# A change to a kernel

A Trainium2 kernel in Tile. Each change is traced through the code before it is run; then its result is given, and at the end why.

## The inputs

From the reference program:

~~~python
D_MODEL = 1024
BATCH = 1
SEQ = 512
DEPTH = 1
CHUNK = 64
D_MIX = 2 * D_MODEL
SSD_WIDTH = D_MIX // 2
SSD_HEAD_DIM = 64
SSD_HEADS = SSD_WIDTH // SSD_HEAD_DIM
SSD_GROUPS = 2
SSD_HPG = SSD_HEADS // SSD_GROUPS
SSD_STATE = 128
SSD_CONV = 4
SSD_CONV_CH = SSD_WIDTH + 2 * SSD_GROUPS * SSD_STATE
SC_WIDTH = D_MIX - SSD_WIDTH
SC_GROUP_DIM = 64
SC_GROUPS = SC_WIDTH // SC_GROUP_DIM
SC_CONV = 3
IN_COLS = SSD_WIDTH + SSD_CONV_CH + SSD_HEADS + 3 * SC_WIDTH
N_EXPERT_GROUPS = 4
EXPERTS_PER_GROUP = 8
N_EXPERTS = N_EXPERT_GROUPS * EXPERTS_PER_GROUP
TOP_K_IN_GROUP = 2
D_FF_EXPERT = D_MODEL // 2
EXPERT_BLOCK = 128
EPS = 1e-6
GRID_W = 64
CTX_LEN = 256
ATT_HEADS = 16
ATT_KV_HEADS = 4
ATT_HEAD_DIM = 64
ATT_GROUP = ATT_HEADS // ATT_KV_HEADS
WINDOW = 128
ATT_BLOCK = 128
ROPE_BASE = 10000.0
ATT_SCALE = ATT_HEAD_DIM ** -0.5
ML_HEADS = 4
ML_QK_DIM = 128
ML_V_DIM = 256
ML_CHUNK = 128
D_FF = 2816
CONV_W = 3
NEG_INF = -1e30
ATT_Q_W = ATT_HEADS * ATT_HEAD_DIM
def setup_inputs(seed=0):
    out = dict(first_inputs(seed))
    for name, value in second_inputs(seed + 1).items():
        if name != "x":
            out[name + "_2"] = value
    return out
def setup_inputs(seed=0):
    import zlib
    import numpy as np
    out = dict(_drawn_inputs(seed))
    spreads = {}
    factors = {'ssd_conv_b': 3.81,
     'ssd_norm': 2.984,
     'final_norm': 2.77,
     'ctx_2': 3.579,
     'b_mod_2': 2.816,
     'norm1_w_2': 8.0,
     'q_norm_w_2': 8.0,
     'k_norm_w_2': 8.0,
     'attn_sink_2': 8.0,
     'ml_norm_w_2': 49.777,
     'norm2_w_2': 8.0,
     'conv_b_2': 8.0}
    for name, (base, spread) in spreads.items():
        noise = np.random.default_rng([zlib.crc32(name.encode()), seed]).standard_normal(out[name].shape)
        drawn = base * np.exp(spread * noise) if base else spread * noise
        out[name] = jnp.asarray(drawn.astype(out[name].dtype))
    for name, factor in factors.items():
        out[name] = (out[name] * factor).astype(out[name].dtype)
    return out
~~~

## The kernel

This version passes the check below. Parts that the changes do not touch are left out, as marked.

~~~python
from collections import deque
from contextlib import ExitStack
from itertools import chain, cycle, islice
import numpy as np
import concourse.bass as bass
import concourse.tile as tile
from concourse import mybir
from concourse.bass import ds
from concourse._compat import with_exitstack
F32 = mybir.dt.float32
F32R = mybir.dt.float32r
BF16 = mybir.dt.bfloat16
# ... lines 13 to 16 left out
PSUM = bass.MemoryType.PSUM
DRAM = bass.MemoryType.DRAM
EPS = 1e-6
P = 128
T = 512
D = 1024
NT = 4
KD = 8
def _cols(v):
    return np.ascontiguousarray(np.asarray(v, np.float32).reshape(-1, P).T)
class Pack:
    def __init__(self):
        self.at = {}
        self.n = 0
    def add(self, name, n):
        self.at[name] = (self.n, n)
        self.n += n
    def __getitem__(self, name):
        o, n = self.at[name]
        return slice(o, o + n)
# ... lines 37 to 45 left out
for _n, _w in (("ident", 128), ("tri", 128), ("ones", 128), ("hid", 16), ("gsum", 32),
# ... lines 47 to 51 left out
ROWS = 36
# ... lines 53 to 55 left out
CL = 256
NSLOT = 64
def host_consts():
    c = np.zeros((P, CS.n), np.float32)
    c[:, CS["ident"]] = np.eye(P)
# ... lines 61 to 92 left out
    def tile(self, shape, dt, tag="", name=None, **kw):
        if tag in self.rows:
            return self.rows[tag][0:shape[0], 0:shape[1]]
        return self.pool.tile(shape, dt, tag=tag, name=name, **kw)
class K:
    def __init__(self, ctx, tc, a, stop=None, start=None):
        self.ctx, self.tc, self.nc, self.a, self.stop, self.start = ctx, tc, tc.nc, a, stop, start
    def split(self, hi, lo, src, eng=None):
        nc = self.nc
        nc.scalar.activation(hi, src, AF.Copy)
# ... lines 103 to 120 left out
    def transpose_split(self, src, tt, hi, lo, nk=KD, pool=None):
        nc = self.nc
        pool, tag = pool or (self.aux, "ax")
        for g in range(nk // 4):
            ps = pool.tile([P, 4, P], F32, tag=tag, name="tps")
            for j in range(4):
                k = g * 4 + j
                nc.tensor.transpose(ps[:, j, :], src[:, k * P:(k + 1) * P], self.ident)
            h = hi[:, g * 4:g * 4 + 4, tt * P:(tt + 1) * P]
            nc.scalar.activation(h, ps, AF.Copy)
# ... lines 131 to 137 left out
    def pool(self, name, bufs=1, side="right"):
# ... lines 139 to 148 left out
    def dense(self, parts, mode, evac, cols=512, nt=NT, tick=None, eng=None):
# ... lines 150 to 152 left out
        ps = [self.mm.tile([P, 512], F32, tag="mm", name=f"mm{i}") for i in range(nb)]
# ... lines 154 to 183 left out
    def run(self):
        self.setup()
        if self.start == "C":
# ... lines 187 to 194 left out
            self.ctx_keys(None)
# ... lines 196 to 202 left out
        else:
            self.phase_a()
            if self.stop == "A":
                self.dump_x()
                self.aux.release()
                self.mm.release()
# ... lines 209 to 213 left out
            if self.stop == "B":
                self.dump_x()
                self.aux.release()
                self.mm.release()
                self.kvp.release()
                self.ringa.release()
                self.xpool.release()
                return
        self.phase_c()
    def setup(self):
        nc, tc, a, ctx = self.nc, self.tc, self.a, self.ctx
        self.const = ctx.enter_context(tc.tile_pool(name="const", bufs=1, side="left"))
        self.ring = ctx.enter_context(tc.tile_pool(name="ring", bufs=3, side="left"))
        self.dram = ctx.enter_context(tc.tile_pool(name="dram", bufs=1, space=DRAM))
        self.mm = self.psum("mm", 4)
        self.aux = self.psum("aux", 4)
        self.mst = self.const.tile([P, 8, 257], F32, name="ml_state")
        self.mcf = self.const.tile([ROWS, 1], F32, name="ml_m")
        self.xpool = self.pool("xp", side="left")
        self.x = self.xpool.tile([P, NT, D], F32, name="x_res")
        self.pv = self.const.tile([P, PV.n], F32, name="pv")
        nc.scalar.dma_start(self.pv, a["pv"])
        for t in range(NT):
            nc.sync.dma_start(self.x[:, t, :], a["x"][0, t * P:(t + 1) * P, :])
        self.ringa = self.pool("ringa", bufs=2, side="left")
        self.set_rings([(self.ring, 3), (self.ringa, 2)])
        self.wide = self.pool("wide")
        self.cst = self.const.tile([P, CS.n], F32, name="cst")
        nc.scalar.dma_start(self.cst, a["cst"])
        self.ident = self.cst[:, CS["ident"]]
        self.tri = self.cst[:, CS["tri"]]
        self.ones = self.cst[:, CS["ones"]]
        self.rw = self.const.tile([P, RW.n], F32, name="rw")
        nc.scalar.dma_start(self.rw, bass.AP(tensor=a["rw"].tensor, offset=a["rw"].offset,
                                             ap=[[0, P], [1, RW.n]]))
        self.mhalf = self.const.tile([P, 8], F32, name="mhalf")
        nc.vector.memset(self.mhalf, -0.5)
        self.rsel = self.const.tile([GR, ROWS], F32R, name="rsel")
        nc.vector.tensor_copy(self.rsel, self.cst[0:GR, CS["rsel"]])
        self.mod = self.dram.tile([2, 6 * D], F32, name="mod")
        self.xd = self.dram.tile([T, D], F32, name="x_spill")
        self.ad = self.dram.tile([2, P, 8, T], F32R, name="att_spill")
        self.yd = self.dram.tile([P, 8, T], F32, name="y_spill")
        self.mod_at = 0
    def mod_steps(self, n):
        for _ in range(n):
            if self.mod_at < 24:
                self.mod_step(self.mod_at)
                self.mod_at += 1
    def mod_step(self, i):
        nc, a = self.nc, self.a
        wm, bm = a["w_mod_2"][0], a["b_mod_2"]
        g, k = divmod(i, KD)
        if i == 0:
            mp = self.const
            cc = self.pv[:, PV["cc"]]
            th = mp.tile([P, 16], F32, name="cth")
            nc.scalar.activation(th, cc, AF.Tanh, scale=0.5)
            sc = mp.tile([P, 16], F32, name="csilu")
            nc.vector.scalar_tensor_tensor(sc, th, 1.0, cc, op0=ALU.add, op1=ALU.mult)
            self.cw = mp.tile([P, KD, 2, 16], F32, name="cw")
            nc.vector.tensor_scalar(self.cw.rearrange("p k r m -> p (k r) m"),
                                    sc[:, :, None].to_broadcast([P, 16, 16]), 0.5, None, op0=ALU.mult)
        if k == 0:
            self.mod_bt = self.bt_pool.tile([P, 512], F32, tag="bt", name="bt")
            for j in range(4):
                o = g * 2048 + j * 512
                nc.scalar.dma_start(self.mod_bt[32 * j:32 * j + 32, :],
                                    bass.AP(tensor=bm.tensor, offset=bm.offset + o, ap=[[0, 32], [1, 512]]))
            self.mod_ps = self.aux.tile([P, 512], F32, tag="ax", name="pmod")
        ps = self.mod_ps
        w = self.load_w(wm[P * k:P * k + P, g * 2048:g * 2048 + 2048], 1, 2048)
        for j in range(4):
            nc.tensor.matmul(ps[32 * j:32 * j + 32, :], self.cw[:, k].rearrange("p r m -> p (r m)"),
                             w[:, 0, j * 512:j * 512 + 512], start=(k == 0), stop=(k == 7),
                             skip_group_check=True)
        if k == KD - 1:
            mt = self.mod_bt
            nc.vector.tensor_add(mt, ps, mt)
            for j in range(4):
# ... lines 294 to 300 stand in the diff
        cx = self.pool("ctxp", side="left")
        self.bt_pool = cx
        bp = self.pool("b_act")
        rt = self.pool("b_rt")
        for _ in self.ctx_in:
            pass
        self.route(bp, rt)
        self.ctx_keys(None)
        self.mod_steps(4)
        rt.release()
        cx.release()
        self.wsp.release()
        wk = self.pool("b_wk", bufs=1)
        ringl = self.pool("ringl", bufs=2, side="left")
        self.set_rings([(ringm, 2), (self.ring, 3), (self.ringa, 2), (ringl, 2)])
        self.loads = self.expert_loads()
        self.ahead = deque()
        self.prefetch(9)
        gp = self.pool("b_gates")
        rows = RowTiles(gp, self.mst[:, 2:8], ("gic", "gfc", "gna", "gl1", "lp_sg", "lp_qg"))
        gates = chain(self.ctx_keys_norm(rows), self.ctx_gates(rows))
        def one():
            next(gates, None)
        def over():
            for _ in gates:
                pass
            gp.release()
            self.prefetch(9)
            op = self.pool("ovfl")
            self.overflow(op, wk)
            op.release()
            self.ringr = self.pool("ringr", bufs=1)
            self.add_ring(self.ringr)
        def norms():
            self.fn = self.mst[:, 2:8].rearrange("p a b -> p (a b)")[:, 0:D]
            fn = a["final_norm"]
            nc.scalar.dma_start(self.fn, bass.AP(tensor=fn.tensor, offset=fn.offset, ap=[[0, P], [1, D]]))
            self.mod_cols(wk)
        self.experts(bp, wk, ({**{i: one for i in range(1, 8)}, 11: norms}, {8: over}))
        self.ringr.release()
        ringl.release()
        ringm.release()
        wk.release()
        bp.release()
        self.wide.release()
        self.set_rings([(self.ring, 3), (self.ringa, 2)])
    def prefetch(self, n):
        self.ahead.extend(self.load_w(src) for src in islice(self.loads, n))
    def expert_w(self):
        if not self.ahead:
            self.prefetch(1)
        return self.ahead.popleft()
    def expert_loads(self):
        a = self.a
        wg, wu, wd = a["w_gate"][0], a["w_up"][0], a["w_down"][0]
        for e0 in range(0, 32, 2):
            for src in (wg, wu):
                for h in range(2):
                    for i in range(2):
                        yield src[e0 + i][h * 512:h * 512 + 512]
            for dh in range(2):
                for i in range(2):
                    yield wd[e0 + i][:, dh * 512:dh * 512 + 512]
    def kvc_alloc(self):
        self.kvp = self.pool("kvc", side="left")
        self.kc = [self.kvp.tile([P, 4, CL], F32R, name=f"kc{i}") for i in range(2)]
        self.vc = self.kvp.tile([P, 2, 256], F32, name="vc")
        self.hc = [self.kvp.tile([P, KD, CL], F32R, name=f"hcT{i}") for i in range(2)]
        self.ck = self.mst[:, 0:2, 0:256]
        self.cew = self.kvp.tile([P, 2, 8], F32, name="c_ew")
        self.cbc = self.kvp.tile([P, 8, 4], F32, name="c_bc")
    def route(self, bp, rt):
        nc, tc, a = self.nc, self.tc, self.a
        E = 32
        iota = self.cst[:, CS["iota"]]
        riota = self.cst[:, CS["riota"]]
        g, wr = self.route_in
        tris = rt.tile([P, P], BF16, name="tris", bufs=1)
        nc.vector.tensor_sub(tris, self.tri, self.ident)
        oneb = rt.tile([P, P], BF16, name="oneb", bufs=1)
        nc.vector.tensor_copy(oneb, self.ones)
# ... lines 382 to 387 stand in the diff
            hn = hns[t // 2][:, t % 2, :]
            ss = self.xss[:, 0, t:t + 1]
            nc.vector.tensor_add(ss, ss, self.xss[:, 1, t:t + 1])
            last[0] = self.inv_rms(ss, ss, 1.0 / D)
            last[1] = nc.vector.scalar_tensor_tensor(hn, self.x[:, t, :], ss, g, op0=ALU.mult, op1=ALU.mult)
            return hn
        def logits(t, hn):
            hT = hTs[:, :, t % 2 * P:t % 2 * P + P]
            for q in range(2):
                ps = self.aux.tile([P, 4, P], F32, tag="ax", name="tps")
                for j in range(4):
                    k = q * 4 + j
                    nc.tensor.transpose(ps[:, j, :], hn[:, k * P:(k + 1) * P], self.ident)
                if q == 0:
                    nc.vector.tensor_copy(hT[:, 4 * q:4 * q + 4, :], ps)
# ... lines 403 to 411 stand in the diff
        for t in range(NT):
            logits(t, hn[t])
# ... lines 414 to 426 stand in the diff
            p = bp if tag in ("posm", "ov", "gsel") else rt
            return p.tile([P] + shape, F32, tag="r_" + tag, name=tag, bufs=1)
        def first_max(v, n, tag):
            m = new([NT, 1], tag + "m")
            nc.vector.tensor_reduce(m, v, op=ALU.max, axis=AX.X)
            eq = new([NT, n], tag + "q")
            nc.vector.tensor_tensor(eq, v, m.to_broadcast([P, NT, n]), op=ALU.is_equal)
            nc.vector.tensor_mul(eq, eq, riota[:, None, :n].to_broadcast([P, NT, n]))
            i = new([NT, 1], tag + "i")
            nc.vector.tensor_reduce(i, eq, op=ALU.max, axis=AX.X)
            nc.vector.tensor_tensor(eq, riota[:, None, :n].to_broadcast([P, NT, n]),
                                    i.to_broadcast([P, NT, n]), op=ALU.is_equal)
            return m, i, eq
        gm, gi, goh = first_max(gl, 4, "g")
        ge = new([NT, 4], "ge")
        nc.vector.tensor_sub(ge, gl, gm.to_broadcast([P, NT, 4]))
        nc.scalar.activation(ge, ge, AF.Exp)
        gw = new([NT, 1], "gw")
        nc.vector.tensor_reduce(gw, ge, op=ALU.add, axis=AX.X)
        es = new([NT, 8], "es")
        em = new([NT, 4, 8], "em")
        nc.vector.tensor_mul(em, el, goh[:, :, :, None].to_broadcast([P, NT, 4, 8]))
        nc.vector.tensor_reduce(es, em.rearrange("p t g e -> p t e g"), op=ALU.add, axis=AX.X)
        m1, i1, oh1 = first_max(es, 8, "e1")
        nc.vector.scalar_tensor_tensor(es, oh1, -3.0e38, es, op0=ALU.mult, op1=ALU.add)
        m2, i2, oh2 = first_max(es, 8, "e2")
        d = new([NT, 1], "d")
        nc.vector.tensor_sub(d, m2, m1)
        nc.scalar.activation(d, d, AF.Exp)
        den = new([NT, 1], "den")
        nc.vector.scalar_tensor_tensor(den, d, 1.0, gw, op0=ALU.add, op1=ALU.mult)
        self.gate = new([NT, 2], "gate")
        nc.vector.reciprocal(self.gate[:, :, 0:1], den)
        nc.vector.tensor_mul(self.gate[:, :, 1:2], self.gate[:, :, 0:1], d)
        sel2 = new([2, NT, 4, 8], "sel2")
        for j, oh in enumerate((oh1, oh2)):
            nc.vector.tensor_mul(sel2[:, j], goh[:, :, :, None].to_broadcast([P, NT, 4, 8]),
                                 oh[:, :, None, :].to_broadcast([P, NT, 4, 8]))
        sel2 = sel2.rearrange("p j t g e -> p j t (g e)")
        sel = new([NT, E], "sel")
        nc.vector.tensor_add(sel, sel2[:, 0], sel2[:, 1])
        selb = rt.tile([P, NT, E], BF16, name="selb", bufs=1)
        nc.vector.tensor_copy(selb, sel)
        pp = self.aux.tile([P, NT + 1, E], F32, tag="ax", name="ppos")
        for t in range(NT + 1):
            for u in range(min(t + 1, NT)):
                nc.tensor.matmul(pp[:, t, :], tris if u == t else oneb, selb[:, u, :], start=(u == 0),
                                 stop=(u == min(t, NT - 1)))
        pos = new([NT + 1, E], "pos")
        nc.vector.tensor_copy(pos, pp)
        cnt = pos[:, NT, :]
        posm = new([NT, E], "posm")
        nc.vector.scalar_tensor_tensor(posm, pos[:, 0:NT, :], 1.0, sel, op0=ALU.add, op1=ALU.mult)
        nc.vector.tensor_scalar(posm, posm, -1.0, None, op0=ALU.add)
        self.posm = posm
        nb = new([E], "nb")
        nc.vector.tensor_scalar(nb, cnt, float(NSLOT), None, op0=ALU.is_gt)
        for k in range(2, T // NSLOT):
            nc.vector.scalar_tensor_tensor(nb, cnt, float(NSLOT * k), nb, op0=ALU.is_gt, op1=ALU.add)
        ov = new([2, E], "ov")
        src = nb
        for i, s in enumerate((1, 2, 4, 8, 16)):
            dst = new([E], f"cs{i}")
            nc.vector.tensor_copy(dst[:, 0:s], src[:, 0:s])
            nc.vector.tensor_add(dst[:, s:], src[:, s:], src[:, :E - s])
            src = dst
        nc.vector.tensor_copy(ov[:, 1], src)
        nc.vector.tensor_sub(ov[:, 0], src, nb)
        self.ov = ov
        self.nov = bp.tile([1, 1], I32, name="nov")
        nc.vector.tensor_copy(self.nov, src[0:1, E - 1:E])
        gs = new([NT, E], "gsel")
        g2 = new([NT, E], "g2")
        nc.vector.tensor_mul(gs, sel2[:, 0], self.gate[:, :, 0:1].to_broadcast([P, NT, E]))
        nc.vector.tensor_mul(g2, sel2[:, 1], self.gate[:, :, 1:2].to_broadcast([P, NT, E]))
        nc.vector.tensor_add(gs, gs, g2)
        self.gsel = gs
        self.gshl = bp.tile([P, NT, E, 2], F32R, name="gshl")
        nc.vector.tensor_copy(self.gshl[:, :, :, 0], gs)
        nc.vector.tensor_sub(self.gshl[:, :, :, 1], gs, self.gshl[:, :, :, 0].bitcast(F32))
    def overflow(self, op, wk):
        nc, tc, a = self.nc, self.tc, self.a
        E, S = 32, NSLOT
# ... lines 510 to 513 left out
        with tc.If(nov > 0), tc.For_i(0, nov, 1) as b:
# ... lines 515 to 535 left out
            pt = new([NT, E], "pt")
            pb = new([NT, 2], "pb")
            ib = i1[:, None, :].to_broadcast([P, NT, E])
            nc.vector.scalar_tensor_tensor(pt, self.posm, 1.0, ib, op0=ALU.add, op1=ALU.mult)
            nc.vector.tensor_reduce(pb[:, :, 0:1], pt, op=ALU.add, axis=AX.X)
            nc.vector.tensor_scalar(pb[:, :, 0:1], pb[:, :, 0:1], r[:, 1:2], None, op0=ALU.add)
            nc.vector.tensor_mul(pt, self.gsel, ib)
            nc.vector.tensor_reduce(pb[:, :, 1:2], pt, op=ALU.add, axis=AX.X)
# ... lines 544 to 551 left out
            for wsrc in (wg, wu):
                ps = self.mm.tile([P, 512], F32, tag="mm", name="opgu")
# ... lines 554 to 562 left out
            hT = self.ffn_mid(wk, pgu[0], pgu[1], S)
            py = [self.mm.tile([P, 512], F32, tag="mm", name=f"opy{i}") for i in range(2)]
            for f in range(4):
# ... lines 566 to 568 left out
                for dh in range(2):
                    nc.tensor.matmul(py[dh][0:S, :], hT[:, f, 0:S], w[:, dh, :], start=(f == 0),
# ... lines 571 to 574 left out
            pt2 = self.aux.tile([P, NT, P], F32, tag="ax", name="oST")
            for t in range(NT):
                nc.tensor.transpose(pt2[0:S, t, :], Sg[:, t, :], self.ident)
            ST = new([NT, P], "oST")[0:S]
            nc.vector.tensor_copy(ST, pt2[0:S])
            for t in range(NT):
                for dh in range(2):
                    dc = slice(dh * 512, dh * 512 + 512)
                    po = self.mm.tile([P, 512], F32, tag="mm", name="opo")
# ... lines 584 to 586 left out
    def ffn_mid(self, wk, pg, pu, np_):
# ... lines 588 to 593 left out
        pt = self.aux.tile([P, 4, P], F32, tag="ax", name="phT")
        for f in range(4):
            nc.tensor.transpose(pt[:, f, :np_], sg[:np_, f * P:(f + 1) * P], self.ident[:np_, :np_])
        hT = wk.tile([P, 4, P], F32, tag="hT", name="hT", bufs=2)
        nc.scalar.activation(hT[:, :, :np_], pt[:, :, :np_], AF.Copy)
        return hT
    def gather(self, xg, S, n):
        nc = self.nc
        for q in range(KD // 2):
            px = self.aux.tile([P, 2, n], F32, tag="ax", name="pxg")
# ... lines 604 to 609 left out
            nc.scalar.activation(xg[:, 2 * q:2 * q + 2, :], px, AF.Copy)
# ... lines 611 to 618 left out
    def take_back(self, wk, S, ST, grp):
        nc = self.nc
        gs = wk.tile([P, 2], F32, tag="gs", name="gs")
        for pr in range(2):
            sc = slice(pr * P, pr * P + P)
            pt = self.aux.tile([P, NT, P], F32, tag="ax", name="pST")
            for t in range(NT):
                nc.tensor.transpose(pt[:, t, :], S[:, t, sc].bitcast(F32), self.ident)
            nc.scalar.activation(ST[:, pr, :], pt.rearrange("p t c -> p (t c)"), AF.Copy)
            pg = self.aux.tile([P, 4], F32, tag="ax", name="pgs")
# ... lines 629 to 637 left out
    def experts(self, bp, wk, extra):
        nc = self.nc
        SST = self.wide.tile([P, 2 * D], F32R, tag="cva", name="SST")
        S = SST[:, 0:D].rearrange("p (t c) -> p t c", t=NT)
        ST = SST[:, D:2 * D].rearrange("p (r c) -> p r c", r=2)
        xg = self.wide.tile([P, KD, 4 * NSLOT], F32, tag="u", name="xg")
        for grp in range(8):
            self.dispatch(S, xg, grp)
            for pr in range(2):
# ... lines 647 to 650 left out
                for _ in range(2):
                    ps = self.mm.tile([P, 512], F32, tag="mm", name="pgu")
# ... lines 653 to 656 left out
                    for k in range(KD):
                        for i in range(2):
                            c = (pr * 2 + i) * NSLOT
                            nc.tensor.matmul(ps[64 * i:64 * i + 64, :], xg[:, k, c:c + NSLOT],
                                             ws[i][k // 4][:, k % 4, :], start=(k == 0), stop=(k == KD - 1),
                                             skip_group_check=True)
# ... lines 663 to 665 left out
                hT = self.ffn_mid(wk, pgu[0], pgu[1], P)
                if 2 * grp + pr in extra[0]:
                    extra[0][2 * grp + pr]()
                for dh in range(2):
                    dc = slice(dh * 512, dh * 512 + 512)
                    ws = [self.expert_w() for i in range(2)]
                    py = self.mm.tile([P, 512], F32, tag="mm", name="pyd")
                    for f in range(4):
                        for i in range(2):
                            nc.tensor.matmul(py[64 * i:64 * i + 64, :], hT[:, f, 64 * i:64 * i + 64],
                                             ws[i][:, f, :], start=(f == 0), stop=(f == 3),
                                             skip_group_check=True)
                    g1 = gs[:, pr:pr + 1]
                    nc.scalar.activation(yh[:, dc], py, AF.Copy, scale=g1)
                    nc.vector.scalar_tensor_tensor(yl[:, dc], py, g1, yh[:, dc].bitcast(F32),
                                                   op0=ALU.mult, op1=ALU.subtract)
                for t in range(NT):
                    for dh in range(2):
                        dc = slice(dh * 512, dh * 512 + 512)
                        po = self.aux.tile([P, 512], F32, tag="ax", name="pcomb")
# ... lines 686 to 705 left out
    def phase_a_body(self, act, wk):
# ... lines 707 to 749 left out
        psd = self.aux.tile([P, T], F32, tag="ax", name="psd")
# ... lines 751 to 766 left out
        for half in range(2):
            u = self.wide.tile([P, 4, T], F32, tag="u", name="u")
            cv = self.wide.tile([P, 4, T], F32, tag=("cva", "cvb")[half], name="cv")
            def ev_c(i, ps):
                nc.scalar.activation(u[:, i, :], ps, AF.Copy)
# ... lines 772 to 778 left out
            stat = self.aux.tile([P, T], F32, tag="ax", name="stat")
# ... lines 780 to 801 left out
            for i in range(4):
                pb = self.aux.tile([P, T], F32, tag="ax", name="pb")
# ... lines 804 to 812 left out
        for g in range(2):
            pz = self.aux.tile([P, T], F32, tag="ax", name="pz")
# ... lines 815 to 841 left out
        for dh in range(2):
# ... lines 843 to 847 left out
            dcol = slice(dh * 512, dh * 512 + 512)
# ... lines 849 to 873 left out
    def headnorm_rope(self, wk, src, nh, rope, t):
# ... lines 875 to 882 left out
        for h in range(2):
            a, b = slice(32 * h, 32 * h + 32), slice(32 - 32 * h, 64 - 32 * h)
# ... lines 885 to 890 left out
    def k_stack(self, wk, kr, dst, cols, bufs=1):
        nc = self.nc
        for pr in range(2):
# ... lines 894 to 896 left out
            nc.scalar.activation(ks[:, :, 0], src, AF.Copy)
            nc.vector.tensor_sub(ks[:, :, 1], src, ks[:, :, 0].bitcast(F32))
            pt = self.aux.tile([P, 2, 2, P], F32, tag="ax", name="pks")
            for h in range(2):
                for j in range(2):
                    nc.tensor.transpose(pt[:, h, j, :],
                                        ks[:, h, j].rearrange("p r d -> p (r d)").bitcast(F32), self.ident)
            for j in range(2):
                nc.scalar.activation(dst[j][:, 2 * pr:2 * pr + 2, cols], pt[:, :, j, :], AF.Copy)
    def gate_rows(self, wk, rp, hi, lo, n, tag, tags=("gwp", "gwh", "gwl")):
# ... lines 907 to 910 left out
        ps = self.aux.tile([P, 512], F32, tag="ax", name="pgr")
        for k0 in range(0, KD, 4):
            ks = slice(k0, k0 + 4)
# ... lines 914 to 937 left out
    def ml_rows(self, rp, gi, gf, n, init, tag):
# ... lines 939 to 945 left out
        for d in range(2):
            r = slice(32 * d, 32 * d + 4)
            def v(ap):
                return ap[:, ::-1] if d else ap
            for c in range(n // P):
                cs = slice(c * P, c * P + P)
# ... lines 952 to 961 left out
    def ml_prev(self, rp, mo, nc_, init, tag):
# ... lines 963 to 965 left out
        f, g = slice(0, 4), slice(32, 36)
# ... lines 967 to 977 left out
    def u_cols(self, rp, u, n, tag):
        nc = self.nc
        k = n // P
        pt = self.aux.tile([P, k, ROWS], F32, tag="ax", name="pu")
        for c in range(k):
            nc.tensor.transpose(pt[:, c, :], u[:, c * P:c * P + P], self.ident[0:ROWS, 0:ROWS])
        uc = rp.tile([P, k, ROWS], F32, tag="uc" + tag, name="uc")
        nc.vector.tensor_copy(uc, pt)
# ... lines 986 to 990 left out
    def mod_cols(self, pool):
# ... lines 992 to 997 left out
        ps = self.aux.tile([P, 32], F32, tag="ax", name="pmc")
        nc.tensor.transpose(ps, rows, self.ident[0:32, 0:32])
# ... lines 1000 to 1003 left out
    def norm_mod(self, pool, src, i, t, hi, lo):
# ... lines 1005 to 1011 left out
        nc.scalar.activation(hn, src, AF.Copy, scale=r)
        yield
        y = pool.tile([P, KD, P], F32, tag="y", name="y", bufs=2)
        tc = slice(t * P, t * P + P)
        for g in range(2):
            ps = self.aux.tile([P, 4, P], F32, tag="ax", name="tps")
            for j in range(4):
                k = 4 * g + j
                nc.tensor.transpose(ps[:, j, :], hn[:, k * P:(k + 1) * P], self.ident)
# ... lines 1021 to 1026 left out
            gs = slice(4 * g, 4 * g + 4)
            self.split(hi[:, gs, tc], lo[:, gs, tc], y[:, gs, :])
    def ctx_norm(self):
# ... lines 1030 to 1049 left out
        g, wr = rin[:, 0:D], rin[:, D:D + KD * 36].rearrange("p (k c) -> p k c", k=KD)
        nf = a["norm_ffn"]
        nc.sync.dma_start(g, bass.AP(tensor=nf.tensor, offset=nf.offset, ap=[[0, P], [1, D]]))
        nc.sync.dma_start(wr, a["wr"].rearrange("(k p) c -> p k c", p=P))
        self.route_in = g, wr
    def ctx_transpose(self):
        for t in range(2):
            self.transpose_split(self.hcn[:, t, :], t, self.hc[0], self.hc[1], pool=(self.mm, "mm"))
# ... lines 1058 to 1060 left out
    def ctx_keys(self, tick):
        nc = self.nc
        def ev(t, ps):
            nc.scalar.activation(self.ck[:, t, :], ps[:, 0:256], AF.Copy)
            nc.scalar.activation(self.vc[:, t, :], ps[:, 256:512], AF.Copy)
        self.ctx_dense(AK, ev, tick, self.nc.gpsimd)
    def ctx_keys_norm(self, cx):
        for t in range(2):
# ... lines 1069 to 1071 left out
            self.k_stack(cx, kr, self.kc, slice(t * P, t * P + P))
    def ctx_gates(self, cx):
# ... lines 1074 to 1092 left out
        pb = self.aux.tile([P, 8, 4], F32, tag="ax", name="pml")
# ... lines 1094 to 1107 left out
    def ctx_state(self, cx, tick):
# ... lines 1109 to 1112 left out
        def ev_k(t, ps):
            nc.scalar.activation(mk[:, t, :], ps, AF.Copy, scale=float(P) ** -0.5)
        self.ctx_dense(MK, ev_k, tick)
        for hf in range(2):
            def ev_v(t, ps):
                nc.scalar.activation(mv[:, t, 2 * hf:2 * hf + 2, 0:256], ps.rearrange("p (h v) -> p h v", h=2),
                                     AF.Copy)
            self.ctx_dense(MV + 512 * hf, ev_v, tick)
        for i in range(2):
            for d in range(2):
                c = i if d == 0 else 1 - i
                for h in range(4):
# ... lines 1125 to 1128 left out
                    ps = self.aux.tile([P, 257], F32, tag="ax", name="pst")
                    nc.tensor.matmul(ps, kw, mv[:, c, h, :], start=True, stop=True)
                    C = self.mst[:, j, :]
                    if i == 0:
                        nc.scalar.activation(C, ps, AF.Copy)
# ... lines 1134 to 1137 left out
    def phase_c(self):
# ... lines 1139 to 1143 left out
        pt = self.pool("c_tmp", bufs=2)
        cx = self.pool("ctx2", side="left")
        self.wsp = self.pool("wspx", bufs=2, side="left")
        norms = self.c_norms(pt, hi, lo)
# ... lines 1148 to 1152 left out
        pt.release()
# ... lines 1154 to 1157 left out
    def c_norms(self, pt, hi, lo):
        nc = self.nc
        for t in range(NT):
            xn = pt.tile([P, D], F32, tag="xn", name="xn")
            self.rms_rows(pt, self.x[:, t, :], self.fn, xn, True)
            yield
            nc.gpsimd.dma_start(self.xd[t * P:t * P + P, :], xn)
            yield from self.norm_mod(pt, xn, 0, t, hi, lo)
            yield
    def att_stage(self, ph, hi, lo, w):
# ... lines 1168 to 1180 left out
        nc.vector.tensor_copy(idr, self.ident)
# ... lines 1182 to 1187 left out
        def rope_tables(wr, name):
            cw = pa.tile([P, NT, 64], F32, name="cw" + name)
            sw = pa.tile([P, NT, 64], F32, name="sw" + name)
            for h in range(2):
                x, y = slice(32 * h, 32 * h + 32), slice(32 - 32 * h, 64 - 32 * h)
                nc.vector.tensor_mul(cw[:, :, x], cos, wr[:, None, x].to_broadcast([P, NT, 32]))
                nc.vector.scalar_tensor_tensor(sw[:, :, x], sin, -1.0 if h == 0 else 1.0,
                                               wr[:, None, y].to_broadcast([P, NT, 32]), op0=ALU.mult,
# ... lines 1196 to 1218 left out
        def ev_kv(raw, t, ps):
            nc.scalar.activation(raw[:, 0:256], ps[:, 0:256], AF.Copy)
            nc.scalar.activation(v[:, t, :], ps[:, 256:512], AF.Copy)
        def ev_q(raw, t, ps):
            nc.scalar.activation(raw, ps, AF.Copy)
        def keys(raw):
            for t in range(NT):
                kr = self.headnorm_rope(wk, raw[t][:, 0:256], 4, kt, t)
                self.k_stack(wk, kr, kst, slice(t * P, t * P + P), 2)
                yield
        def queries(raw, qst):
            for t in range(NT):
                for hf in range(2):
# ... lines 1232 to 1234 left out
                    nc.scalar.activation(qs[:, :, 0, :], q3, AF.Copy)
                    nc.vector.tensor_sub(qs[:, :, 1, :], q3, qs[:, :, 0, :].bitcast(F32))
                    pq = self.tile_tr("pqs")
                    for h in range(4):
                        nc.tensor.transpose(pq[:, h, :],
                                            qs[:, h].rearrange("p r d -> p (r d)").bitcast(F32), self.ident)
                    nc.scalar.activation(qst[:, 4 * hf:4 * hf + 4, t * P:t * P + P], pq, AF.Copy)
                    yield
        def attend(pr, qst, queries):
            self.aux.release()
            self.mm.release()
            sps = self.psum("scores", 3)
            self.mm = self.psum("att", 2)
            self.tr = self.mm, "mm"
# ... lines 1249 to 1265 left out
            self.mm.release()
            sps.release()
            self.mm = self.psum("mm", 4)
            self.aux = self.psum("aux", 4)
            self.tr = self.aux, "ax"
        def to_T(dst, scale):
            def ev(i, ps):
                nc.scalar.activation(dst[:, i, :], ps, AF.Copy, scale=scale)
            return ev
        self.tr = self.aux, "ax"
# ... lines 1276 to 1291 left out
    def att_scores(self, wk, sps, kst, mask, idr, nsink, u):
# ... lines 1293 to 1296 left out
        ms = slice(P if qb == 0 else 0, 2 * P if qb == NT - 1 else 3 * P)
# ... lines 1298 to 1301 left out
        def head(i):
            kv, h = u.heads[i][0], h0[i]
            ps = sps.tile([P, 8, P], F32, tag="sc", name="psc").rearrange("p j s -> p (j s)")
            pl, pc = ps[:, a:4 * P], ps[:, 4 * P:4 * P + CL]
            nc.tensor.matmul(pl, u.qs[i], kst[0][:, kv, c0 * P:c0 * P + n], start=True, stop=False)
            nc.tensor.matmul(pc, u.qs[i], kst[0][:, kv, T:T + CL], start=True, stop=False)
            nc.tensor.matmul(pl, u.qs[i], kst[1][:, kv, c0 * P:c0 * P + n], start=False, stop=False)
            nc.tensor.matmul(pc, u.qs[i], kst[1][:, kv, T:T + CL], start=False, stop=True)
            nc.tensor.matmul(pl, idr, mask[:, ms], start=False, stop=True)
# ... lines 1311 to 1324 left out
            for k in range(4):
                pk = u.p[k][:, :n + CL]
                if k < 2:
                    nc.scalar.activation(pk, pk, AF.Copy, scale=r[:, k:k + 1])
# ... lines 1329 to 1331 left out
    def att_values(self, wk, v, u):
# ... lines 1333 to 1335 left out
        def block(s):
            pt = self.mm.tile([P, 4, P], F32, tag="mm", name="ppt")
            for i in range(4):
                nc.tensor.transpose(pt[:, i, :], u.p[i][:, s * P:(s + 1) * P], self.ident)
            PT[s] = wk.tile([P, 4, P], F32, tag="PT", name="PT", bufs=6)
            if s not in (1, 4):
                nc.vector.tensor_copy(PT[s], pt)
            else:
                nc.scalar.activation(PT[s], pt, AF.Copy)
            if s < nk - 1:
                return
            po = self.mm.tile([P, 2, P], F32, tag="mm", name="pav")
            for s in range(nk):
                vs = u.c0 + s if s < u.nl else 4 + s - u.nl
                for x in range(2):
                    kv = 2 * u.pr + x
                    nc.tensor.matmul(po[64 * x:64 * x + 64], v[:, vs, kv * 64:kv * 64 + 64],
                                     PT[s][:, 2 * x:2 * x + 2, :], start=(s == 0), stop=(s == nk - 1),
                                     skip_group_check=True)
            k = u.pr * 4 + u.g2 * 2
            cs = slice(u.qb * P, u.qb * P + P)
# ... lines 1357 to 1361 left out
    def ml_decays(self, hi, lo):
# ... lines 1363 to 1392 left out
        for h in range(4):
            pS = self.aux.tile([P, NT, P], F32, tag="ax", name="pS")
            for c in range(NT):
                cs = slice(c * P, c * P + P)
                nc.tensor.matmul(pS[:, c, :], self.mkT[:, h, cs], self.mqT[:, h, cs], start=True, stop=True)
            for d in range(2):
# ... lines 1399 to 1402 left out
                pM = self.aux.tile([P, NT, P], F32, tag="ax", name="pM")
# ... lines 1404 to 1410 left out
                pW = self.aux.tile([P, NT, P], F32, tag="ax", name="pW")
# ... lines 1412 to 1420 left out
    def ml_stage(self, ph, hi, lo, w):
        nc, a = self.nc, self.a
        pao = self.pool("c_ao", side="left")
        at = [pao.tile([P, 8, T], F32R, name=f"attT{j}") for j in range(2)]
        py = self.pool("c_y", side="left")
# ... lines 1426 to 1441 left out
        for c in range(NT):
            pk = self.aux.tile([P, 4, P], F32, tag="ax", name="pk")
            for h in range(4):
                nc.tensor.transpose(pk[:, h, :], self.mkT[:, h, c * P:c * P + P], self.ident)
            nc.scalar.activation(mk[:, c, :], pk.rearrange("p h d -> p (h d)"), AF.Copy)
        nc.vector.memset(mv[:, :, :, 256:257], 1.0)
        for hf in range(2):
            def ev(t, ps):
                nc.scalar.activation(mv[:, t, 2 * hf:2 * hf + 2, 0:256], ps.rearrange("p (h v) -> p h v", h=2),
                                     AF.Copy)
            self.dense([(w[:, MV + 512 * hf:MV + 512 * hf + 512], hi, lo, KD)], "N", ev)
        for i in range(NT):
            for h in range(4):
                for d in range(2):
                    c = i if d == 0 else NT - 1 - i
                    j = 4 * d + h
                    cs = slice(c * P, c * P + P)
                    C = self.mst[:, j, :]
                    pn = self.aux.tile([P, 257], F32, tag="ax", name="pn")
# ... lines 1461 to 1467 left out
                    if i < 2:
                        nc.scalar.activation(dst, pn[:, 0:256], AF.Copy, scale=s[:, 1:2])
# ... lines 1470 to 1472 left out
                    if i < NT - 1:
# ... lines 1474 to 1476 left out
                        pst = self.aux.tile([P, 257], F32, tag="ax", name="pst")
# ... lines 1478 to 1534 left out
        for th in range(2):
            ts = slice(2 * P * th, 2 * P * th + 2 * P)
            for dh in range(2):
                dc = slice(dh * 512, dh * 512 + 512)
# ... lines 1539 to 1547 left out
    def branch(self, wk, hi, lo, w, gcol, wb, bh, bl, first, gth, tick=None):
        nc = self.nc
        for b in range(2):
# ... lines 1551 to 1559 left out
            else:
                yb = wk.tile([P, 4, T], F32, tag="yb", name="yb2", bufs=2)
                nc.gpsimd.dma_start(yb, self.yd[:, 4 * b:4 * b + 4, :])
                def ev_m(i, ps):
# ... lines 1564 to 1567 left out
                    nc.scalar.activation(yh, g, AF.Copy, scale=0.5)
# ... lines 1569 to 1585 left out
    def ffn_stage(self):
# ... lines 1587 to 1595 left out
        pt = self.pool("f_tmp")
        for t in range(NT):
            for _ in self.norm_mod(pt, self.x[:, t, :], 1, t, hi, lo):
                pass
        pt.release()
        self.aux.release()
        mm1, mm2 = self.mm, self.psum("mm2", 4)
# ... lines 1603 to 1614 left out
        for b in range(6):
# ... lines 1616 to 1630 left out
            self.mm = next(mms)
            self.dense([(wu[:, c0:c0 + n * P], hi, lo, KD)], "T", ev_a, cols=n * P)
            c0 += NFF * P
            self.mm = next(mms)
# ... lines 1635 to 1640 left out
        for dh in range(2):
            dc = slice(dh * 512, dh * 512 + 512)
# ... lines 1643 to 1648 left out
            self.mm = next(mms)
# ... lines 1650 to 1656 left out
    def ssd_dt(self, act, wk, psd):
        nc = self.nc
        H = 16
        dtT = wk.tile([16, T], F32, tag="rz", name="dtT")
        nc.vector.tensor_scalar(dtT, psd[0:16, :], self.pv[0:16, PV["dt_bias"]], None, op0=ALU.add)
        pt = self.aux.tile([P, NT, H], F32, tag="ax", name="ptd")
        for c in range(NT):
            nc.tensor.transpose(pt[:, c, :], dtT[:, c * P:(c + 1) * P], self.ident[0:16, 0:16])
# ... lines 1665 to 1668 left out
        nc.vector.tensor_copy(v, pt.rearrange("p c h -> p (c h)"))
# ... lines 1670 to 1683 left out
        pac = self.aux.tile([P, 2, N], F32, tag="ax", name="pac")
# ... lines 1685 to 1697 left out
        pr = self.aux.tile([P, T], F32, tag="ax", name="pr")
        for c in range(NT):
            nc.tensor.transpose(pr[0:48, c * P:(c + 1) * P], ac[:, c, :], self.ident)
        rowhl = act.tile([48, T], F32R, name="rowhl")
        nc.scalar.activation(rowhl, pr[0:48, :], AF.Copy)
# ... lines 1703 to 1718 left out
    def ssd_bc(self, bcg):
        nc = self.nc
        for g in range(2):
            BT, CT = bcg[:, g, :], bcg[:, 2 + g, :]
            pb = self.aux.tile([P, NT, P], F32, tag="ax", name="pB")
            pg = self.aux.tile([P, NT, P], F32, tag="ax", name="pG")
            for c in range(NT):
                cs = slice(c * P, (c + 1) * P)
                nc.tensor.transpose(pb[:, c, :], BT[:, cs], self.ident)
                nc.tensor.matmul(pg[:, c, :], BT[:, cs], CT[:, cs], start=True, stop=True)
            nc.scalar.activation(bcg[:, 4 + g, :], pb.rearrange("p c l -> p (c l)"), AF.Copy)
            nc.vector.tensor_mul(bcg[:, 6 + g, :].rearrange("p (c l) -> p c l", c=NT), pg,
                                 self.tri[:, None, :].to_broadcast([P, NT, P]))
    def ssd(self, act, wk, bcg, yg, hid, g):
# ... lines 1733 to 1740 left out
        hs = slice(g * 8, g * 8 + 8)
# ... lines 1742 to 1745 left out
        for c in range(NT):
            px = self.aux.tile([P, 8, 64], F32, tag="ax", name="px")
            for j in range(4):
                nc.tensor.transpose(px[:, 2 * j:2 * j + 2, :], yg[:, j, c * P:(c + 1) * P], self.ident)
# ... lines 1750 to 1755 left out
            pst = self.aux.tile([P, 512], F32, tag="ax", name="pst")
# ... lines 1757 to 1765 left out
        for hp in range(4):
            py = self.aux.tile([P, T], F32, tag="ax", name="py")
            MT, CE = [], []
            for s in range(2):
                h = 8 * g + 2 * hp + s
                pr = self.aux.tile([P, T], F32, tag="ax", name="prow")
                nc.tensor.matmul(pr, hid[:, h:h + 1].to_broadcast([48, P]), rowhl, start=True, stop=True)
                m = wk.tile([P, T], F32, tag="MT", name="MT")
                for c in range(NT):
                    cs = slice(c * P, (c + 1) * P)
# ... lines 1776 to 1785 left out
            for c in range(NT):
                cs = slice(c * P, (c + 1) * P)
                for s in range(2):
                    q = (2 * hp + s) * 64
                    nc.tensor.matmul(py[s * 64:s * 64 + 64, cs], s16[:, c, q:q + 64], MT[s][:, cs],
                                     start=True, stop=(c == 0), skip_group_check=True)
                if c:
                    for s in range(2):
                        q = (2 * hp + s) * 64
                        nc.tensor.matmul(py[s * 64:s * 64 + 64, cs], s16[:, 3 + c, q:q + 64],
                                         CE[s][:, cs.start - P:cs.stop - P], start=False, stop=True,
                                         skip_group_check=True)
# ... lines 1798 to 1833 left out
def device_inputs(i):
    d = {n: np.ascontiguousarray(i[n]) for n in DIRECT}
    d["cst"], d["ct"] = host_consts(), host_consts2()
    d["pv"], d["rw"], d["wr"] = host_pv(i), host_rw(i), host_wr(i)
# ... lines 1838 to 1856 left out
~~~

## The check

Each version is built for the chip and then run in the instruction-level simulator with its race detector on. The run must end, and the outputs must be finite and agree with the reference within bounds. A version can fail by a data race, a semaphore race, a deadlock, NaN or inf, wrong values, a read of memory that it has not written, or a refusal by the build. The simulator fills memory that was never written with NaN and refuses most reads of bytes that still belong to an earlier tile. Tile gives a tile its slot at its first write; tiles of one tag take their slots in the order in which the code first writes them, while other ready work may be reordered; a deadlock over slots is found when the kernel is built.

## Change 1, to the kernel above

~~~diff
--- before.py
+++ after.py
@@ -294,7 +294,7 @@
                 o = g * 2048 + j * 512
                 nc.scalar.dma_start(self.mod[:, o:o + 512], mt[32 * j:32 * j + 32:16, :])
     def phase_b(self):
-        nc, a = self.nc, self.a
+        nc, tc, a = self.nc, self.tc, self.a
         self.kvc_alloc()
         ringm = self.pool("ringm", bufs=2, side="left")
         self.wsp = self.pool("wspb", bufs=2, side="left")
@@ -382,6 +382,9 @@
         self.hh = bp.tile([P, NT, D], F32R, name="hn_hi")
         self.hl = bp.tile([P, NT, D], F32R, name="hn_lo")
         pl = self.aux.tile([P, T], F32, tag="ax", name="plog")
+        lgT = rt.tile([100, T], F32, name="lgT")
+        nc.gpsimd.memset(lgT, 0.0)
+        pt = self.mm.tile([P, NT, 100], F32, tag="mm", name="plt")
         hTs = rt.tile([P, KD, 2 * P], F32, name="hnT_f")
         hns = [self.wide.tile([P, 2, D], F32, tag=n, name="hn_f") for n in ("cva", "cvb")]
         def norm(t):
@@ -403,9 +406,10 @@
                 else:
                     nc.scalar.activation(hT[:, 4 * q:4 * q + 4, :], ps, AF.Copy)
             for k in range(KD):
-                nc.tensor.matmul(pl[0:36, t * P:(t + 1) * P], wr[:, k, :], hT[:, k, :], start=(k == 0),
-                                 stop=(k == KD - 1))
-        last = [None, None]
+                i = k % 2
+                nc.tensor.matmul(pl[64 * i:64 * i + 36, t * P:(t + 1) * P], wr[:, k, :], hT[:, k, :], start=(k < 2),
+                                 stop=(k >= KD - 2), skip_group_check=True)
+        last = self.route_last = [None, None]
         hn = [norm(t) for t in range(NT)]
         with tc.issue_after(last[0].ins), tc.issue_after(last[1].ins):
             self.ctx_transpose()
@@ -414,13 +418,13 @@
         with tc.issue_after(last[0].ins):
             for t in range(NT):
                 self.split(self.hh[:, t, :], self.hl[:, t, :], hn[t], (nc.gpsimd, nc.vector)[t // 2])
-        lgT = rt.tile([36, T], F32, name="lgT")
-        nc.vector.tensor_copy(lgT, pl[0:36, :])
-        pt = self.aux.tile([P, NT, 36], F32, tag="ax", name="plt")
+        lg = rt.tile([P, NT, 36], F32, name="lg", bufs=1)
+        nc.vector.tensor_copy(lgT[0:36], pl[0:36])
+        nc.scalar.activation(lgT[64:100], pl[64:100], AF.Copy)
         for t in range(NT):
-            nc.tensor.transpose(pt[:, t, :], lgT[:, t * P:(t + 1) * P], self.ident[0:36, 0:36])
-        lg = rt.tile([P, NT, 36], F32, name="lg", bufs=1)
-        nc.vector.tensor_copy(lg, pt)
+            nc.tensor.transpose(pt[:, t, :], lgT[:, t * P:(t + 1) * P], self.ident[0:100, 0:100])
+        nc.vector.tensor_copy(lg, pt[:, :, 0:36])
+        nc.vector.tensor_add(lg, lg, pt[:, :, 64:100])
         gl = lg[:, :, 0:4]
         el = lg[:, :, 4:36].rearrange("p t (g e) -> p t g e", g=4)
         def new(shape, tag):
~~~

### Trace

1. The hunks, in order.
 - `phase_b` binds `tc`.
 - In `route`, `lgT` becomes a `[100, T]` tile of `rt`, is zeroed by `nc.gpsimd.memset`, and is created earlier. `pt` moves from `aux` to `self.mm`, tag `mm`, shape `[P, NT, 100]`.
 - The logit matmuls alternate between partitions 0-35 and 64-99 of `pl`, with `start=(k < 2)` and `stop=(k >= KD - 2)`.
 - `last` is also bound to `self.route_last`.
 - `lg` is created earlier. `lgT` is filled by VectorE for rows 0-35 and ScalarE for rows 64-99. The transposes use `ident[0:100, 0:100]`. `lg` becomes a copy plus an add of two column ranges of `pt`.

2. `tc` and `route_last`. `self.tc` is set in `K.__init__`, so the binding resolves. `last` remains the same two-element list, since chained assignment binds both names to one object. `last[0].ins` and `last[1].ins` still read what `norm(t)` stores. No printed line reads `route_last`. Neither binding emits an instruction.

3. Accumulation over `k`. For t=0, k=0: i=0, output `pl[0:36, 0:128]`, start true. k=1: i=1, output `pl[64:100, 0:128]`, start true. k=2 and k=3: both starts false, so they accumulate on rows 0-35 and 64-99. k=6 and k=7: stop true on both. Even chunks 0,2,4,6 sum below, odd chunks 1,3,5,7 above; together all 8.
 Can the start at k=1 clear the bits of the group open since k=0? The Trainium skill's PSUM page puts the zero region at the bank times the written 32-partition quadrants. 36 outputs from 0 cover quadrants 0 and 1; 36 from 64 cover quadrants 2 and 3. The regions are disjoint, so neither clears the other.
 At t=1 the start on columns 128-255 clears bits over the whole bank in quadrants 0 and 1, but t=0's group there had its last matmul at k=6. Only bits are cleared, not data. At t=3 the same holds for columns 384-511. The sums survive.

4. Placement of these matmuls. The output starts at partition 0 or 64, both legal column positions; 64+36=100 stays below 128. The contraction is all 128 rows for both, so they are not different row tiles sharing a bank; they are column tiles on separate partitions. `skip_group_check=True` appears in the same form in `experts`. Both operands keep their shapes: `wr[:, k, :]` is [128,36], `hT[:, k, :]` is [128,128]. The instruction form is legal.

5. Who fills `lgT` before the transposes read 100 rows? `nc.vector.tensor_copy(lgT[0:36], pl[0:36])` writes 0-35 and `nc.scalar.activation(lgT[64:100], pl[64:100], AF.Copy)` writes 64-99. Rows 36-63 come from `nc.gpsimd.memset(lgT, 0.0)`, on SBUF, which GpSimd may write. Could the memset land after the copies and zero the logits? It comes earlier in code and overlaps both tiles' writes; Tile tracks the write-after-write and emits the wait. Rows 36-63 of `pl` are unwritten, and neither copy reads them. Both reads lie inside what the matmuls wrote: all 512 columns over four t.

6. PSUM conflicts on `pl`. VectorE reads quadrants 0-1 and ScalarE quadrants 2-3 of one bank. Different quadrants may be accessed together, and Tile serializes same-bank pairs of two engines within a tensor besides. The reads also wait on the matmuls that wrote their rows. The 36-partition accesses from 64 end at 99, inside the memory. No collision.

7. Transposes. The input `lgT[:, t*P:(t+1)*P]` is [100,128], the identity [100,100], the output `pt[:, t, :]` [128,100]. Per partition `pt` takes 4*100*4 = 1600 bytes, below the 2048-byte bank. t=3 covers floats 300-399. Each transpose writes whole columns once, so clearing of bits by later ones harms nothing. Columns 0-35 hold the even sums, 64-99 the odd sums; `pt[:, :, 0:36]` and `pt[:, :, 64:100]` pick exactly those.
 `nc.vector.tensor_add(lg, lg, pt[:, :, 64:100])` has one SBUF and one PSUM input, so the limit of one PSUM tensor is kept. Its read of `lg` follows the copy on the same engine; the skill warns that a VectorE read-after-write needs a semaphore, and Tile tracks that dependency. In-place elementwise use of `lg` has identical input and output patterns. `gl` and `el` then read the added `lg`.

8. Could moving `pt` to `mm` tie up slots? `mm` has 4 banks. The early `tile()` call takes none; the slot comes at the first transpose. Before that, `ctx_transpose` writes tag `mm` through `transpose_split(..., pool=(self.mm, "mm"))`: two tiles for each of two t, four in all. `pt` is the fifth in order and takes the slot of the first, freed once its split reads have run. Do those reads need `pt`? They write `self.hc` from `ps` and the printed part depends on `hcn` and the `last` norms only. `issue_after` adds edges to `last`, which stem from norms that need no logits. `ctx_keys` writes its tiles after `pt`, whose readers are the copy and add. No cycle is seen.
 In `aux`, `pl` holds one bank, an open `mod_ps` may hold another, and `tps` rotates through the rest; the old fifth demand from `pt` is gone there.

9. Space. `lgT` uses T*4 = 2048 bytes per partition at 36 or 100 rows alike, and `lg` keeps its size and `bufs=1`. `rt` gains nothing. Moving the allocation earlier inside the one-buffer pool adds no slot.

10. Values. Splitting the sum of eight chunks into even and odd fp32 partial sums changes rounding only at fp32 level. `first_max` compares `lg` with its own maximum, so its equality test stays exact. A top-k flip would need near-tied logits, which no printed line indicates.

11. Weighing. The riskiest new access is the 100-row read of `lgT`, closed by the memset of rows 36-63 and the two ordered copies. Next is the interleaved pair of groups in `pl`, closed by disjoint quadrants. The `mm` slot order also runs forward. The forecast is a pass, with the left-out part of `transpose_split` and any rounding-driven routing flip as the residual risk.

Verdict before the run: it passes the check (chance of passing: 90 in 100).

### Result

The version passed the check.

## Why change 1 passed

A near version failed with a data race:

~~~text
PsumBankConflict: PSUM bank conflict (core 0): PE WRITE(plt_3133) and the earlier PE WRITE(plt_3133) both use PSUM bank 0, partitions 0-31, and nothing orders them: the earlier instruction is PE instruction #1865 and engine PE is only synchronized with PE instructions through #1864. PSUM collision: two Tensor Engine matmuls from different row tiles (stationary operands at SBUF partitions 0 and 64, tiling mode 64x128) write the same PSUM bank quadrant (partitions 0-127 and 0-127) without ordering. The PE array runs different row tiles of one tiling mode concurrently; on trn2 this is NRT error 1004 (PSUM_COLLISION) at 4 or more fp32 columns per matmul and silently wrong sums at 1-2 columns.
[cut]
~~~

From that version to this one (the hunks that bear on the fault; one other is left out):

~~~diff
--- before.py
+++ after.py
@@ -385,5 +384,6 @@
         pl = self.aux.tile([P, T], F32, tag="ax", name="plog")
         lgT = rt.tile([100, T], F32, name="lgT")
-        pt = self.mm.tile([P, 2, NT, 36], F32, tag="mm", name="plt")
+        nc.gpsimd.memset(lgT, 0.0)
+        pt = self.mm.tile([P, NT, 100], F32, tag="mm", name="plt")
         hTs = rt.tile([P, KD, 2 * P], F32, name="hnT_f")
         hns = [self.wide.tile([P, 2, D], F32, tag=n, name="hn_f") for n in ("cva", "cvb")]
@@ -406,14 +406,8 @@
                 else:
                     nc.scalar.activation(hT[:, 4 * q:4 * q + 4, :], ps, AF.Copy)
-            tc = slice(t * P, (t + 1) * P)
             for k in range(KD):
                 i = k % 2
-                nc.tensor.matmul(pl[64 * i:64 * i + 36, tc], wr[:, k, :], hT[:, k, :], start=(k < 2),
+                nc.tensor.matmul(pl[64 * i:64 * i + 36, t * P:(t + 1) * P], wr[:, k, :], hT[:, k, :], start=(k < 2),
                                  stop=(k >= KD - 2), skip_group_check=True)
-            nc.vector.tensor_copy(lgT[0:36, tc], pl[0:36, tc])
-            nc.scalar.activation(lgT[64:100, tc], pl[64:100, tc], AF.Copy)
-            for i in range(2):
-                nc.tensor.transpose(pt[:, i, t, :], lgT[64 * i:64 * i + 36, tc],
-                                    self.ident[64 * i:64 * i + 36, 64 * i:64 * i + 36])
         last = self.route_last = [None, None]
         hn = [norm(t) for t in range(NT)]
@@ -426,6 +420,10 @@
                 self.split(self.hh[:, t, :], self.hl[:, t, :], hn[t], (nc.gpsimd, nc.vector)[t // 2])
         lg = rt.tile([P, NT, 36], F32, name="lg", bufs=1)
-        nc.vector.tensor_copy(lg, pt[:, 0])
-        nc.vector.tensor_add(lg, lg, pt[:, 1])
+        nc.vector.tensor_copy(lgT[0:36], pl[0:36])
+        nc.scalar.activation(lgT[64:100], pl[64:100], AF.Copy)
+        for t in range(NT):
+            nc.tensor.transpose(pt[:, t, :], lgT[:, t * P:(t + 1) * P], self.ident[0:100, 0:100])
+        nc.vector.tensor_copy(lg, pt[:, :, 0:36])
+        nc.vector.tensor_add(lg, lg, pt[:, :, 64:100])
         gl = lg[:, :, 0:4]
         el = lg[:, :, 4:36].rearrange("p t (g e) -> p t g e", g=4)
~~~

The easiest place to break was the transposing of two logit halves at partitions 0 and 64 into one PSUM bank. This version issues `nc.tensor.transpose(pt[:, t, :], lgT[:, t * P:(t + 1) * P], self.ident[0:100, 0:100])`: the operand is all 100 rows from partition 0, so all four transposes of `pt` use the same row position.

The near version instead transposed `lgT[64 * i:64 * i + 36, tc]` for i of 0 and 1 into the one tile `pt`. Its message names exactly that: two PE writes to `plt`, stationary operands at partitions 0 and 64, tiling mode 64x128, unordered in bank 0.

The rule is in the message and in the Trainium skill's PSUM page: different row tiles of one tiling mode must not write one bank quadrant at once, and queue order on TensorE does not order them.

Reading 100 rows brings in rows 36-63, which neither copy writes. `nc.gpsimd.memset(lgT, 0.0)` fills them. The logit matmuls into `pl` differ only in column position: each contracts over 128 rows, and rows 0-35 and 64-99 lie in separate quadrant pairs.

On a chip. No chip run of this version is shown, and a pass in the simulator leaves that open.

The trace in hindsight. The forecast was right. Step 5, with the memset, and steps 3 and 4, with the separate quadrants and common row tile of the logit matmuls, carried it. The row-tile question was put only to those matmuls; step 7 did not ask it of the transposes, where the near version failed, though its [100,128] input from partition 0 answers it. Step 10 is false in "`first_max` compares `lg` with its own maximum": it is called on `gl`, a slice of `lg`, and twice on `es`, a masked sum over `el`. Step 8 rested partly on a left-out line of `transpose_split`; the pass settles that no slot deadlock arises, and also that no routing flip takes values out of bounds on these inputs.

To carry over. When partial results at partitions 0 and 64 are transposed into one PSUM tile, check whether the transposes start at different row positions; if one transpose spans the gap instead, check that the gap rows are written first.
